# A change to a kernel

A Trainium2 kernel in Tile for eight cores. Each change is traced through the code before it is run; then its result is given, and at the end why.

## The inputs

From the reference program:

~~~python
D_MODEL = 1024
BATCH = 1
SEQ = 1024
DEPTH = 1
MEM_LEN = 256
SSM_WIDTH = D_MODEL // 2
SSM_GROUP = 16
SSM_GROUPS = SSM_WIDTH // SSM_GROUP
SSM_STATE = 64
SSM_LOG_STEP_MIN = math.log(1e-3)
SSM_LOG_STEP_MAX = math.log(1e-1)
GLA_WIDTH = D_MODEL - SSM_WIDTH
GLA_HEADS = 4
GLA_DV = GLA_WIDTH // GLA_HEADS
GLA_DK = GLA_DV // 2
GLA_KEY_WIDTH = GLA_HEADS * GLA_DK
GLA_GATE_RANK = 16
GLA_TAU = 16.0
GLA_CHUNK = 16
MIX_WIDTH = SSM_WIDTH + GLA_WIDTH
IN_COLS = SSM_WIDTH + 2 * GLA_KEY_WIDTH + 2 * GLA_WIDTH + GLA_GATE_RANK
MEM_HEADS = 4
MEM_HEAD_DIM = D_MODEL // MEM_HEADS
D_FF = 4 * D_MODEL
DN_ALPHA = (2.0 * DEPTH) ** 0.25
DN_BETA = (8.0 * DEPTH) ** -0.25
LN_EPS = 1e-5
kernel_name = "hybrid_s5_gla_memxattn_deepnorm"
~~~

The reference program's inputs, by name, type and shape, before any split over the cores:

~~~text
x: bfloat16 [1, 1024, 1024]
mem: bfloat16 [1, 256, 1024]
emb_ln_g: bfloat16 [1024]
emb_ln_b: bfloat16 [1024]
mem_ln_g: bfloat16 [1024]
mem_ln_b: bfloat16 [1024]
w_in: bfloat16 [1, 1024, 2064]
ssm_lam_re: bfloat16 [1, 32, 64]
ssm_lam_im: bfloat16 [1, 32, 64]
ssm_log_step: bfloat16 [1, 32]
ssm_b_re: bfloat16 [1, 32, 64, 16]
ssm_b_im: bfloat16 [1, 32, 64, 16]
ssm_c_re: bfloat16 [1, 32, 16, 64]
ssm_c_im: bfloat16 [1, 32, 16, 64]
ssm_d: bfloat16 [1, 32, 16]
w_glu: bfloat16 [1, 512, 512]
b_glu: bfloat16 [1, 512]
w_gate_up: bfloat16 [1, 16, 256]
b_gate: bfloat16 [1, 256]
gla_norm_g: bfloat16 [1, 512]
w_out: bfloat16 [1, 1024, 1024]
ln1_g: bfloat16 [1, 1024]
ln1_b: bfloat16 [1, 1024]
w_mq: bfloat16 [1, 1024, 1024]
w_mkv: bfloat16 [1, 1024, 2048]
w_mo: bfloat16 [1, 1024, 1024]
ln2_g: bfloat16 [1, 1024]
ln2_b: bfloat16 [1, 1024]
w_ff1: bfloat16 [1, 1024, 4096]
w_ff2: bfloat16 [1, 4096, 1024]
ln3_g: bfloat16 [1, 1024]
ln3_b: bfloat16 [1, 1024]
~~~

## The kernel

This version passes the check below.

~~~python
import math
import ml_dtypes
import numpy as np
import concourse.bass as bass
from concourse import mybir
F32 = mybir.dt.float32
BF16 = mybir.dt.bfloat16
F16 = mybir.dt.float16
U16 = mybir.dt.uint16
ACT = mybir.ActivationFunctionType
ALU = mybir.AluOpType
AX = mybir.AxisListType
ALPHA = 2.0 ** 0.25
EPS = 1e-5
GROUPS = [list(range(8))]
NM = 9 + 128
def input_shard_spec():
    every = ("core_a", "core_b", "hbm")
    grouped = {
        k: (None, every, None) for k in ("ssm_lam_re", "ssm_lam_im", "ssm_d")
    }
    grouped.update(
        {k: (None, every, None, None) for k in ("ssm_b_re", "ssm_b_im", "ssm_c_re", "ssm_c_im")}
    )
    return {
        "x": (None, every, None),
        "w_mkv": (None, None, every),
        "ssm_log_step": (None, every),
        **grouped,
    }
def bc(ap, axis, n):
    a = ap.unsqueeze(axis)
    shape = list(a.shape)
    shape[axis] = n
    return a.to_broadcast(shape)
def kernel(tc, ins, outs):
    nc = tc.nc
    out = outs[0]
    p = np.arange(128)
    ident_np = np.eye(128, dtype=np.float32)
    sel_np = np.zeros((128, 2, 2, 128), np.float32)
    sel_np[p, p // 64, 0, p % 64] = 1
    sel_np[p, p // 64, 1, 64 + p % 64] = 1
    sel_bf = sel_np.reshape(128, 512).astype(ml_dtypes.bfloat16)
    ident_bf = ident_np.astype(ml_dtypes.bfloat16)
    j, i = p[:, None], p[None, :]
    m0 = ((j // 16 == i // 16) & (j <= i)).astype(np.uint16)
    m1 = (j // 16 < i // 16).astype(np.uint16)
    tt, tp = p[None, :], p[:, None]
    def between(lo, hi):
        return ((tp > lo) & (tp <= hi)).astype(np.float32)
    dm = [between(tt // 16 * 16 + 7, tt) - between(tt, tt // 16 * 16 + 7)]
    for s_ in (64, 32, 16):
        rf_ = tt // (2 * s_) * (2 * s_) + s_ - 1
        dm.append(between(rf_, tt) + between(tt, rf_))
    dm += [between(tt * 0 - 1, tt), between(tt, tt * 0 + 127)]
    dm_np = np.concatenate(dm, 1).astype(ml_dtypes.bfloat16)
    cb_np = np.concatenate([ident_bf.view(np.uint16), m0, m1, sel_bf.view(np.uint16)], 1)
    mult = np.concatenate([np.arange(9), 8 * np.arange(128)]).astype(np.float32)
    mult_np = mult[None, :]
    pid_np = (7 - np.arange(8)[None, :] < np.arange(8)[:, None]).astype(np.float32)
    cb_d = nc.inline_tensor(cb_np, name="c_u16")
    mult_d = nc.inline_tensor(mult_np, name="c_mult")
    pid_d = nc.inline_tensor(pid_np, name="c_pid")
    dm_d = nc.inline_tensor(dm_np.view(np.uint16), name="c_dm")
    from contextlib import ExitStack
    with ExitStack() as es:
        cst = es.enter_context(tc.sbuf_pool(name="cst", bufs=1))
        wp = es.enter_context(tc.sbuf_pool(name="wp", bufs=1))
        big = es.enter_context(tc.sbuf_pool(name="big", bufs=5))
        wk = es.enter_context(tc.sbuf_pool(name="wk", bufs=1))
        sm = es.enter_context(tc.sbuf_pool(name="sm", bufs=2))
        ps = es.enter_context(tc.psum_pool(name="ps", bufs=1))
        es_a = ExitStack()
        wa = es_a.enter_context(tc.sbuf_pool(name="wa", bufs=1))
        def bank(dtype=F32, shape=(128, 512)):
            return ps.tile(list(shape), dtype, name="bank", tag="bank", bufs=4)
        def acc1(n, shape=(128, 512)):
            return ps.tile(list(shape), F32, name="acc%d" % n, tag="acc%d" % n, bufs=1)
        def trb(dt=BF16):
            return ps.tile([128, 8, 128], dt, name="trb", tag="trb", bufs=2)
        def after(later, first, sync=False):
            tc.add_manual_dep(later.ins, first.ins.name, mybir.DependencyInfo(
                mybir.DependencyClass.Sync if sync else mybir.DependencyClass.NoSync, mybir.DependencyReason.DATA),
                reason="order")
        zero = cst.tile([128, 512], BF16, name="zero")
        mhalf = cst.tile([128, 4], F32, name="mhalf")
        ones = cst.tile([128, 128], F32, name="ones")
        Sh = wa.tile([128, 2, 2, 132], BF16, name="Sh")
        nc.vector.memset(zero[:], 0.0)
        nc.vector.memset(mhalf[:], -0.5)
        nc.vector.memset(ones[:], 1.0)
        nc.vector.memset(Sh[:, :, :, 0:4], 0.0)
        dummy = cst.tile([128, 1], F32, name="dummy")
        V, G, A, PE = nc.vector, nc.gpsimd, nc.scalar, nc.tensor
        def table(func):
            A.activation(dummy[:], zero[:, 0:1], func)
        def warm(n, t=None):
            t = bank() if t is None else t
            for _ in range(n):
                PE.matmul(t[:], zero[:, 0:128], zero[:], start=True, stop=True)
        vecs = [("emb_ln_g", 8), ("emb_ln_b", 8), ("mem_ln_g", 8), ("mem_ln_b", 8), ("ln1_g", 8),
                ("ln1_b", 8), ("ln2_g", 8), ("ln2_b", 8), ("b_glu", 4), ("gla_norm_g", 4)]
        col, r0 = {}, 0
        prow0 = cst.tile([16, 128], BF16, name="prow0")
        prow1 = cst.tile([56, 128], BF16, name="prow1")
        pload = {}
        for n, (k, m) in enumerate(vecs):
            if n == 2:
                r0 = 32
            col[k] = r0
            src = ins[k]
            src = (src[:] if len(src.shape) == 1 else src[0]).rearrange("(a b) -> a b", b=128)
            pload[k] = ((prow0[r0:r0 + m, :] if n < 2 else prow1[r0 - 32:r0 - 32 + m, :]), src)
            r0 += m
        def load_vec(k, eng):
            return eng.dma_start(out=pload[k][0], in_=pload[k][1])
        x_sb = wa.tile([128, 1024], BF16, name="x_sb")
        lr_b = cst.tile([128, 2], BF16, name="lr_b")
        li_b = cst.tile([128, 2], BF16, name="li_b")
        ls_b = cst.tile([128, 4], BF16, name="ls_b")
        multb = cst.tile([128, NM], F32, name="multb")
        cb = cst.tile([128, 384], U16, name="cb")
        cbs = cst.tile([128, 512], U16, name="cbs")
        bb = cst.tile([128, 2, 2, 16], BF16, name="bb")
        cc0 = cst.tile([64, 2, 64], BF16, name="cc0")
        wgu = cst.tile([17, 256], BF16, name="wgu")
        dsk = cst.tile([128, 1], BF16, name="dsk")
        dmx = cst.tile([128, 6, 128], U16, name="dmx")
        dmat = dmx[:].rearrange("p a b -> p (a b)").bitcast(BF16)
        pidm = cst.tile([128, 8], F32, name="pidm")
        ident = cb[:, 0:128].bitcast(BF16)
        mk = cb[:, 128:384]
        sel = cbs[:].bitcast(BF16).rearrange("p (h a b) -> p h a b", h=2, a=2)
        st_v = "(q a) s -> (a s) q"
        A.dma_start(out=ls_b[:], in_=ins["ssm_log_step"][0:1, :].to_broadcast([128, 4]))
        A.dma_start(out=li_b[:], in_=ins["ssm_lam_im"][0].rearrange(st_v, a=2))
        A.dma_start(out=cb[:, 0:384], in_=cb_d[:, 0:384])
        A.dma_start(out=multb[:], in_=mult_d[0:1, :].to_broadcast([128, NM]))
        nc.sync.dma_start(out=x_sb[:], in_=ins["x"][0])
        nc.sync.dma_start(out=lr_b[:], in_=ins["ssm_lam_re"][0].rearrange(st_v, a=2))
        load_vec("emb_ln_g", nc.sync)
        load_vec("emb_ln_b", nc.sync)
        for ri, sfx in enumerate(("re", "im")):
            G.dma_start(out=bb[:, ri], in_=ins["ssm_b_" + sfx][0].rearrange("(q a) s h -> (a s) q h", a=2))
        w_in = ins["w_in"][0].rearrange("(k p) c -> p k c", p=128)
        win_a = big.tile([128, 8, 1024], BF16, name="win_a", tag="w")
        win_u, win_qk = win_a[:, :, 0:512], win_a[:, :, 512:1024]
        win_b = big.tile([128, 8, 1024], BF16, name="win_b", tag="w")
        win_v, win_r = win_b[:, :, 0:512], win_b[:, :, 512:1024]
        win_g = wp.tile([128, 8, 16], BF16, name="win_g")
        issued = []
        tiny = []
        def load(dst, src):
            d = nc.sync.dma_start(out=dst, in_=src)
            if len(issued) >= 4:
                tc.add_manual_dep(d.ins, issued[-4].ins.name, mybir.DependencyInfo(
                    mybir.DependencyClass.Sync, mybir.DependencyReason.DATA), reason="few loads in flight")
            issued.append(d)
            if tiny:
                tiny.pop(0)()
        def load2(dst, src, n=4):
            w = dst.shape[1] // n
            for h in range(n):
                load(dst[:, h * w:h * w + w], src[:, h * w:h * w + w])
        load2(win_u, w_in[:, :, 0:512], 2)
        for ri, sfx in enumerate(("re", "im")):
            nc.sync.dma_start(out=cc0[:, ri], in_=ins["ssm_c_" + sfx][0].rearrange("g h s -> (g h) s"))
        nc.sync.dma_start(out=win_g[:], in_=w_in[:, :, 2048:2064])
        nc.sync.dma_start(out=wgu[0:16, :], in_=ins["w_gate_up"][0])
        nc.sync.dma_start(out=wgu[16:17, :], in_=ins["b_gate"][0:1, :])
        load2(win_qk, w_in[:, :, 512:1024])
        nc.sync.dma_start(out=dmx[:].rearrange("p a b -> p (a b)"), in_=dm_d[:, :])
        for a in range(2):
            nc.sync.dma_start(out=dsk[a * 64:a * 64 + 64], in_=ins["ssm_d"][0].rearrange("g h -> (g h)").unsqueeze(1))
        tiny += [lambda k=k: load_vec(k, nc.sync) for k, _ in vecs[2:]]
        tiny.append(lambda: nc.sync.dma_start(out=cbs[:], in_=cb_d[:, 384:896]))
        load2(win_v, w_in[:, :, 1024:1536])
        load2(win_r, w_in[:, :, 1536:2048])
        mem_sb = wa.tile([128, 2, 1024], BF16, name="mem_sb")
        load2(mem_sb[:], ins["mem"][0].rearrange("(a p) d -> p a d", p=128), 2)
        wkv = wp.tile([128, 8, 256], BF16, name="wkv")
        load2(wkv[:], ins["w_mkv"][0].rearrange("(k p) c -> p k c", p=128), 2)
        wglu = wp.tile([128, 4, 512], BF16, name="wglu")
        load2(wglu[:], ins["w_glu"][0].rearrange("(k p) c -> p k c", p=128), 2)
        def load_big(src, name, pool=None):
            t = (pool or big).tile([128, 8, 1024], BF16, name=name, tag="w")
            load2(t, src, 8)
            return t
        kp = "(k p) c -> p k c"
        w_out = load_big(ins["w_out"][0].rearrange(kp, p=128), "w_out")
        w_mq = load_big(ins["w_mq"][0].rearrange(kp, p=128), "w_mq")
        w_mo = load_big(ins["w_mo"][0].rearrange(kp, p=128), "w_mo")
        ff1_d = ins["w_ff1"][0].rearrange(kp, p=128)
        ff2_d = ins["w_ff2"][0].rearrange(kp, p=128)
        g3 = cst.tile([128, 1024], BF16, name="g3")
        b3 = cst.tile([128, 1024], BF16, name="b3")
        nc.sync.dma_start(out=g3[0:1, :], in_=ins["ln3_g"][0:1])
        nc.sync.dma_start(out=b3[0:1, :], in_=ins["ln3_b"][0:1])
        def ln_stats(halves):
            st = sm.tile([128, 2, 6], F32, name="ln_st")
            for h in range(2):
                V.bn_stats(st[:, h], halves[h])
            mv = sm.tile([128, 2], F32, name="ln_mv")
            V.bn_aggr(mv[:], st[:].rearrange("p a b -> p (a b)"))
            return mv
        def rstd(dst, var, eps):
            V.tensor_scalar(var, var, eps, None, ALU.add)
            G.tensor_tensor(dst, var, mhalf[:, 0:1], ALU.pow)
        def ln_norm(halves, eps, after=None, dve=False):
            mv = ln_stats(halves)
            rs = sm.tile([128, 2], F32, name="ln_rs")
            rstd(rs[:, 0:1], mv[:, 1:2], eps)
            xh = sm.tile([128, 1024], F16, name="ln_xh")
            if dve:
                after()
                for h in range(2):
                    V.tensor_scalar(xh[:, h * 512:h * 512 + 512], halves[h], mv[:, 0:1], rs[:, 0:1], ALU.subtract, ALU.mult)
                return xh, None
            V.tensor_scalar(rs[:, 1:2], mv[:, 0:1], -1.0, None, ALU.mult)
            A.activation(xh[:, 512:1024], halves[1], ACT.Identity, bias=rs[:, 1:2])
            V.tensor_scalar(xh[:, 0:512], halves[0], mv[:, 0:1], None, ALU.subtract)
            dg = sm.tile([128, 128], F16, name="ln_dg")
            V.tensor_scalar(dg[:], idh[:], rs[:, 0:1], None, ALU.mult)
            return xh, dg[:]
        def to_T(xh, g, b, name, dst=None, split=(0, 2, 4, 6), mid=None):
            xh, dg = xh
            o = {}
            if dg is None:
                t = {e: trb(F16) for e in (True, False) if (split if e else len(split) < 8)}
                for k in range(8):
                    o[k] = t[k in split][:, k, :]
                    PE.transpose(o[k], xh[:, k * 128:(k + 1) * 128], idh[:])
            else:
                t = [ps.tile([128, 4, 128], F32, name="trb", tag="trb", bufs=2) for _ in range(2)]
                for k in range(8):
                    o[k] = t[k % 2][:, k // 2, :]
                    PE.matmul(o[k], xh[:, k * 128:(k + 1) * 128], dg, start=True, stop=True)
            if mid is not None:
                mid()
            h = dst if dst is not None else wk.tile([128, 8, 128], F16, name=name, tag={"h2T": "yT"}.get(name, name))[:]
            for k in range(8):
                gc = pcol[:, col[g] + k:col[g] + k + 1]
                bcl = pcol[:, col[b] + k:col[b] + k + 1]
                if k in split:
                    V.tensor_scalar(h[:, k, :], o[k], gc, bcl, ALU.mult, ALU.add)
                else:
                    A.activation(h[:, k, :], o[k], ACT.Identity, bias=bcl, scale=gc)
            return h
        uT = wk.tile([128, 8, 64], BF16, name="uT")
        kvg = wk.tile([128, 8, 512], F16, name="kvg")
        NU = 256 + 4
        stg = wk.tile([128, 8, NU], BF16, name="stg")
        gR = wk.tile([128, 8, 64], BF16, name="gR")
        NOUT = 4
        OW = 1024 // NOUT
        es1 = ExitStack()
        cc = es1.enter_context(tc.collective(replica_groups=GROUPS, sems=4,
                                             shared_outs=[uT[:], kvg[:], stg[:], gR[:]]))
        sems = cc.sems
        ms = ExitStack()
        ET = mybir.EngineType
        ms.enter_context(tc.manual_schedule(engines={ET.PE, ET.DVE, ET.Activation, ET.Pool, ET.SP}))
        glr = wa.tile([17, 128], F16, name="glr")
        G.memset(glr[:], 1.0)
        EXt = wa.tile([128, 2, 1216], BF16, name="EX")
        CXt = wa.tile([128, 2, 1216], BF16, name="CX")
        rho = wa.tile([128, 2, 2, 128], F32, name="rho")
        G.memset(EXt[:].bitcast(F32), 0.0)
        G.memset(rho[:], 0.0)
        warm(10)
        idh = cst.tile([128, 128], F16, name="idh")
        pcol = cst.tile([128, 96], F32, name="pcol")
        def small(name, shape=(128, 2)):
            return cst.tile(list(shape), F32, name=name)
        lr, li, stp, zr, th, tmp2, thr = (small(n) for n in ("lr", "li", "stp", "zr", "th", "tmp2", "thr"))
        den, t1, t2, nr, fr, fi = (small(n) for n in ("den", "t1", "t2", "nr", "fr", "fi"))
        ste = small("ste", (128, 4))
        MAGIC = 1.5 * 2.0 ** 23
        C1 = 6.28125
        C2 = 2 * math.pi - 6.28125
        mg = wa.tile([128, 2, 9], F32, name="mg")
        def s5_first():
            V.tensor_copy(idh[:], ident)
            V.tensor_copy(lr[:], lr_b[:])
            V.tensor_copy(li[:], li_b[:])
        def s5_scalars():
            A.activation(ste[:], ls_b[:], ACT.Exp)
            stv = ste[:].rearrange("p (q a) -> p q a", a=2)
            for a in range(2):
                V.tensor_copy(stp[a * 64:a * 64 + 64], stv[a * 64:a * 64 + 64, :, a])
            V.tensor_tensor(th[:], li[:], stp[:], ALU.mult)
            V.tensor_tensor(zr[:], lr[:], stp[:], ALU.mult)
            for q in range(2):
                A.activation(mg[:, q], multb[:, 0:9], ACT.Exp, scale=zr[:, q:q + 1])
        pt = bank(BF16, (128, 1024))
        PE.transpose(pt[:, 0:16], prow0[:], ident[0:16, 0:16])
        warm(2)
        xh = ln_norm([x_sb[:, 0:512], x_sb[:, 512:1024]], EPS, after=s5_first, dve=True)
        V.tensor_copy(pcol[:, 0:16], pt[:, 0:16])
        s5_scalars()
        hT = to_T(xh, "emb_ln_g", "emb_ln_b", "hT", split=(2, 6), mid=lambda: warm(4))
        table(ACT.Sin)
        V.tensor_scalar(tmp2[:], th[:], 1.0 / (2 * math.pi), MAGIC, ALU.mult, ALU.add)
        V.tensor_tensor(t1[:], lr[:], lr[:], ALU.mult)
        V.tensor_scalar(tmp2[:], tmp2[:], MAGIC, None, ALU.subtract)
        V.tensor_tensor(t2[:], li[:], li[:], ALU.mult)
        V.scalar_tensor_tensor(thr[:], tmp2[:], -C1, th[:], ALU.mult, ALU.add)
        V.tensor_tensor(den[:], t1[:], t2[:], ALU.add)
        V.scalar_tensor_tensor(thr[:], tmp2[:], -C2, thr[:], ALU.mult, ALU.add)
        V.reciprocal(den[:], den[:])
        V.tensor_scalar(thr[:], thr[:], 1.0 / (2 * math.pi), None, ALU.mult)
        for q in range(2):
            G.tensor_scalar(rho[:, q, :, 1:128], bc(ones[:, 0:127], 1, 2), mg[:, q, 8:9], None, ALU.mult)
        G.memset(CXt[:].bitcast(F32), 0.0)
        qx = wa.tile([128, 2, 2, 128], BF16, name="qx")
        G.memset(qx[:].bitcast(F32), 0.0)
        pid = nc.gpsimd.partition_id()
        G.dma_start(out=pidm[:], in_=pid_d[bass.ds(pid, 1), :].to_broadcast([128, 8]))
        ang = wa.tile([128, 2, 2, NM], F32, name="ang", tag="f2", bufs=5)
        angt = wa.tile([128, 2, 2, NM], F32, name="angt", tag="f2", bufs=5)
        for a in range(2):
            for q in range(2):
                V.tensor_scalar(ang[:, a, q], multb[:], thr[:, q:q + 1], 0.25 * a, ALU.mult, ALU.add)
        V.tensor_scalar(angt[:], ang[:], MAGIC, MAGIC, ALU.add, ALU.subtract)
        V.tensor_tensor(ang[:], ang[:], angt[:], ALU.subtract)
        sc_t = wa.tile([128, 2, 2, NM], F32, name="sc_t")
        pu = [bank(F32, (128, 2, 128)) for _ in range(2)]
        for n, k in enumerate((0, 1, 2, 3, 4, 5, 6, 7)):
            for m in range(4):
                PE.matmul(pu[m // 2][:, m % 2, :], win_u[:, k, m * 128:(m + 1) * 128], hT[:, k, :],
                          start=(n == 0 and m % 2 == 0), stop=(n == 7 and m % 2 == 1), skip_group_check=True)
        A.activation(sc_t[:], ang[:], ACT.Sin, scale=6.2831845)
        uS = wa.tile([128, 8, 64], BF16, name="uS")
        for mh in range(2):
            for par in range(2):
                for a in range(2):
                    src = pu[mh][a * 64:a * 64 + 64].rearrange("p m (t b) -> p m t b", b=2)[:, :, :, 1 - par]
                    dst = uS[par * 64:par * 64 + 64].rearrange("p (m a) t -> p m a t", a=2)[:, 2 * mh:2 * mh + 2, a, :]
                    (V.tensor_copy if mh else A.copy)(dst, src)
        cc.remote_dma_broadcast_einops(uT[:], uS[:], remote_sem=sems[0], rearrange="R p S f -> S p R f")
        cc.wait_inc(sems[0], 16, acquire=[uT[:]])
        pC = bank(BF16, (128, 1024))
        for ri in range(2):
            for g2 in range(2):
                PE.transpose(pC[g2 * 64:g2 * 64 + 64, ri * 64:ri * 64 + 64], cc0[:, ri, :], ident[0:64, 0:64])
        pg = bank(F32, (128, 512))
        for k in range(8):
            PE.matmul(pg[0:16, 0:128], win_g[:, k, :], hT[:, k, :], start=(k == 0), stop=(k == 7))
        Cs = wa.tile([128, 2, 2, 16], F32, name="Cs")
        Cn = wa.tile([128, 2, 2, 16], F32, name="Cn")
        pCv = pC[:, 0:128].rearrange("p (r q a h) -> p r q a h", r=2, q=2, a=2)
        def c_copy(g2):
            pr = slice(g2 * 64, g2 * 64 + 64)
            V.tensor_copy(Cs[pr], pCv[pr, :, :, g2, :])
        PW = wa.tile([128, 2, 2, 9], F32, name="PW")
        V.tensor_tensor(PW[:, 0], sc_t[:, 1, :, 0:9], mg[:], ALU.mult)
        V.tensor_tensor(PW[:, 1], sc_t[:, 0, :, 0:9], mg[:], ALU.mult)
        table(ACT.Softplus)
        ar, ai = PW[:, 0, :, 1], PW[:, 1, :, 1]
        V.tensor_scalar(nr[:], ar, 1.0, None, ALU.subtract)
        V.tensor_tensor(t2[:], ai, li[:], ALU.mult)
        V.tensor_copy(glr[0:16, :], pg[0:16, 0:128])
        V.tensor_tensor(t1[:], nr[:], lr[:], ALU.mult)
        V.tensor_tensor(zr[:], ai, lr[:], ALU.mult)
        c_copy(0)
        V.tensor_tensor(fr[:], t1[:], t2[:], ALU.add)
        V.tensor_tensor(th[:], nr[:], li[:], ALU.mult)
        c_copy(1)
        V.tensor_tensor(fr[:], fr[:], den[:], ALU.mult)
        G.tensor_scalar(Cn[:], Cs[:], -1.0, None, ALU.mult)
        V.tensor_tensor(fi[:], zr[:], th[:], ALU.subtract)
        Bd = wa.tile([128, 2, 2, 16], F32, name="Bd")
        tb = [wa.tile([128, 2, 16], F32, name="tb%d" % n) for n in range(4)]
        frb, fib = bc(fr[:], 2, 16), bc(fi[:], 2, 16)
        V.tensor_tensor(tb[0][:], bb[:, 0], frb, ALU.mult)
        V.tensor_tensor(fi[:], fi[:], den[:], ALU.mult)
        V.tensor_tensor(tb[2][:], bb[:, 1], frb, ALU.mult)
        V.tensor_tensor(tb[1][:], bb[:, 1], fib, ALU.mult)
        V.tensor_tensor(tb[3][:], bb[:, 0], fib, ALU.mult)
        V.tensor_tensor(Bd[:, 0], tb[0][:], tb[1][:], ALU.subtract)
        V.tensor_tensor(Bd[:, 1], tb[2][:], tb[3][:], ALU.add)
        kT = wa.tile([128, 2, 128], BF16, name="kT")
        def qk_half(n, hp, pq):
            c0 = n * 256 + hp * 128
            for k in range(8):
                PE.matmul(pq[:, hp, :], win_qk[:, k, c0:c0 + 128], hT[:, k, :], start=(k == 0), stop=(k == 7))
        pq = bank(F32, (128, 2, 128))
        qk_half(0, 0, pq)
        pG = bank(F32, (128, 512))
        PE.matmul(pG[:, 0:256], glr[:], wgu[:], start=True, stop=True)
        ga = wa.tile([128, 256], F32, name="ga")
        gk = wa.tile([128, 256], F32, name="gk")
        gkh = wa.tile([128, 2, 256], BF16, name="gkh")
        A.activation(ga[:], pG[:, 0:256], ACT.Softplus, scale=-1.0)
        table(ACT.Exp)
        qk_half(0, 1, pq)
        for h2 in range(2):
            sl = slice(h2 * 64, h2 * 64 + 64)
            A.activation(qx[sl, :, h2, :], pq[sl], ACT.Copy, scale=64.0 ** -0.5)
        pq = bank(F32, (128, 2, 128))
        for hp in range(2):
            qk_half(1, hp, pq)
        A.copy(kT[:], pq[:])
        ff1 = [load_big(ff1_d[:, :, 0:1024], "ff1_0")]
        EX, CX = (t[:, :, 0:1152].rearrange("p r (q k c) -> p r q k c", q=2, c=64) for t in (EXt, CXt))
        w1, w2, w3, w4 = (wa.tile([128, 2, 9, 16], F32, name="w%d" % n) for n in range(1, 5))
        def spread(V, w1, w2, dst, ri, s0, nk, a_r, a_i, x0, x1, op, parts=(0, 1)):
            if 0 in parts:
                V.tensor_tensor(w1[:, :, 0:nk], bc(a_r, 3, 16), bc(x0, 2, nk), ALU.mult)
                V.tensor_tensor(w2[:, :, 0:nk], bc(a_i, 3, 16), bc(x1, 2, nk), ALU.mult)
            if 1 not in parts:
                return
            for g2 in range(2):
                pr = slice(g2 * 64, g2 * 64 + 64)
                dv = dst[pr, ri].rearrange("p (q f) -> p q f", q=2)[:, :, s0 * 64:(s0 + nk) * 64]
                dv = dv.rearrange("p q (k c) -> p q k c", c=64)[:, :, :, g2 * 16:g2 * 16 + 16]
                V.tensor_tensor(dv, w1[pr, :, 0:nk], w2[pr, :, 0:nk], op)
        er, ei = PW[:, 0, :, 0:8], PW[:, 1, :, 0:8]
        dd = cst.tile([128, 2, 64], BF16, name="dd")
        for par in range(2):
            G.tensor_scalar(dd[:, par], ident[:, 64 - 64 * par:128 - 64 * par], dsk[:], None, ALU.mult)
        spread(G, w3, w4, CXt, 1, 0, 9, PW[:, 0], PW[:, 1], Cn[:, 1], Cn[:, 0], ALU.add)
        Fq = wa.tile([128, 5, 2, 2, 128], BF16, name="Fq")
        Fk = wa.tile([128, 5, 2, 128], BF16, name="Fk")
        sc = wa.tile([128, 4, 128], BF16, name="sc")
        G.memset(Fq[:, 3].bitcast(F32), 0.0)
        G.memset(Fk[:, 3].bitcast(F32), 0.0)
        cx0 = (CXt, 0, 0, 9, PW[:, 0], PW[:, 1], Cs[:, 0], Cs[:, 1], ALU.subtract)
        spread(G, w3, w4, *cx0)
        spread(V, w1, w2, EXt, 0, 1, 8, er, ei, Bd[:, 0], Bd[:, 1], ALU.subtract)
        WX = wk.tile([128, 2, 4, 2, 128], BF16, name="WX", tag="A8")
        def wx_half(ri, copy):
            t = trb()
            for n in range(8):
                i2, q = n // 2, n % 2
                PE.transpose(t[:, n, :], EX[:, ri, q, 1 + 2 * i2:3 + 2 * i2, :].rearrange("p k c -> p (k c)"), ident)
            copy(WX[:, ri].rearrange("p a b d -> p (a b) d"), t[:])
        wx_half(0, A.copy)
        V.tensor_scalar(gk[:], ga[:], -1.0 / 16, -10.0, ALU.mult, ALU.max)
        V.tensor_copy(gkh[:, 0], gk[:])
        V.tensor_tensor(gkh[:, 1], gk[:], gkh[:, 0], ALU.subtract)
        E = wa.tile([128, 7, 2, 128], BF16, name="E")
        stS = wk.tile([128, NU], BF16, name="stS")
        pB = bank(F32, (128, 2, 2, 128))
        for hp in range(2):
            for n in range(2):
                PE.matmul(pB[:, hp].rearrange("p a b -> p (a b)"), gkh[:, n, hp * 128:hp * 128 + 128], dmat[:, 512:768],
                          start=(n == 0), stop=(n == 1))
        A.activation(E[:, 5:7].rearrange("p a h b -> p h a b"), pB[:], ACT.Exp)
        dB = wa.tile([128, 2], F32, name="dB")
        A.activation(dB[:], pB[:, :, 0, 127], ACT.Exp)
        pv = bank()
        v = wa.tile([128, 4, 128], BF16, name="v")
        def v_part(ks):
            for k in ks:
                PE.matmul(pv[:], hT[:, k, :], win_v[:, k, :], start=(k == 0), stop=(k == 7))
        v_part(range(4))
        spread(V, w1, w2, EXt, 1, 1, 8, er, ei, Bd[:, 1], Bd[:, 0], ALU.add)
        V.tensor_tensor(Fk[:, 4], kT[:], E[:, 6], ALU.mult)
        wx_half(1, A.copy)
        tk = trb()
        for hp in range(2):
            PE.transpose(tk[:, hp, :], Fk[:, 4, hp, :], ident)
        khat = wa.tile([128, 2, 128], BF16, name="khat")
        V.tensor_copy(khat[:], tk[:, 0:2, :])
        V.tensor_copy(stS[:, 256:258], dB[:])
        V.tensor_tensor(stS[:, 258:260], dB[:], stS[:, 256:258], ALU.subtract)
        uj = uT[:].rearrange("p r (c i) -> p i (r c)", i=4)
        cosT = sc_t[:, 1, :, 9:NM]
        sinT = sc_t[:, 0, :, 9:NM]
        z1 = wa.tile([128, 2, 2, 128], F32, name="z1", tag="f2", bufs=5)
        z2 = wa.tile([128, 2, 2, 128], F32, name="z2", tag="f2", bufs=5)
        Z = wa.tile([128, 2, 2, 128], F32, name="Z", tag="f2", bufs=5)
        Sg = wa.tile([128, 2, 2, 128], F32, name="Sg", tag="f2", bufs=5)
        fl = "p a b c -> p (a b c)"
        def px_half(ri):
            pX = bank(F32, (128, 2, 128))
            for q in range(2):
                for i2 in range(4):
                    PE.matmul(pX[:, q, :], WX[:, ri, i2, q, :], uj[:, 3 - i2, :], start=(i2 == 0), stop=(i2 == 3))
            return pX
        pX = px_half(0)
        V.tensor_tensor(z1[:, :, 0], pX[:], cosT, ALU.mult)
        V.tensor_tensor(z2[:, :, 0], pX[:], sinT, ALU.mult)
        v_part(range(4, 8))
        A.copy(v[:].rearrange("p a b -> p (a b)"), pv[:])
        pX = px_half(1)
        V.tensor_tensor(z2[:, :, 1], pX[:], sinT, ALU.mult)
        V.tensor_tensor(z1[:, :, 1], pX[:], cosT, ALU.mult)
        pU = bank(F32, (128, 2, 128))
        for h in range(4):
            hq, o = h // 2, (h % 2) * 64
            PE.matmul(pU[o:o + 64, hq, :], khat[:, hq, o:o + 64], v[:, h, :], start=True, stop=True)
        A.copy(stS[:, 0:256].rearrange("p (a b) -> p a b", a=2), pU[:])
        cc.remote_dma_broadcast_einops(stg[:], stS[:], remote_sem=sems[1], repeat="R p f -> S p R f")
        cc.wait_inc(sems[1], 16, acquire=[stg[:]])
        npid = wk.tile([128, 8], F32, name="npid")
        G.tensor_scalar(npid[:], pidm[:], -1.0, 1.0, ALU.mult, ALU.add)
        wone = wk.tile([128, 2, 8], F32, name="wone")
        G.memset(wone[:], 0.0)
        G.memset(wone[:, :, 0:1], 1.0)
        G.memset(sc[:], 0.0)
        for hp in range(2):
            pD = bank(F32, (128, 4, 128))
            for n in range(2):
                PE.matmul(pD[:].rearrange("p a b -> p (a b)"), gkh[:, n, hp * 128:hp * 128 + 128], dmat[:, 0:512],
                          start=(n == 0), stop=(n == 1))
            A.activation(E[:, 0, hp], pD[:, 0], ACT.Exp)
            A.activation(E[:, 1, hp], pD[:, 0], ACT.Exp, scale=-1.0)
            A.activation(E[:, 2:5, hp], pD[:, 1:4], ACT.Exp)
        pK = bank(F32, (128, 4, 2, 64))
        for dl in range(4):
            for par in range(2):
                for n in range(4):
                    ri, q = n // 2, n % 2
                    PE.matmul(pK[:, dl, par, :], EX[:, ri, q, 2 * dl + par:2 * dl + par + 2, :].rearrange("p k c -> p (k c)"),
                              CX[:, ri, q, 0, :], start=(n == 0), stop=(n == 3 and dl > 0))
                if dl == 0:
                    PE.matmul(pK[:, 0, par, :], ident, dd[:, par], start=False, stop=True)
        KD = wa.tile([128, 4, 128], BF16, name="KD")
        A.copy(KD[:].rearrange("p a b -> p (a b)"), pK[:].rearrange("p a b c -> p (a b c)"))
        msum = wk.tile([128, 2], F32, name="msum")
        mmv = wk.tile([128, 2, 2], F32, name="mmv")
        mrs = wk.tile([128, 2], F32, name="mrs")
        mxh = [sm.tile([128, 1024], F16, name="ln_xh") for _ in range(2)]
        A.activation(mxh[0][:], mem_sb[:, 0], ACT.Copy, accum_out=msum[:, 0:1])
        A.activation(mxh[0][:], mem_sb[:, 0], ACT.Square, accum_out=msum[:, 1:2])
        pr_ = bank()
        for k in range(8):
            PE.matmul(pr_[:], hT[:, k, :], win_r[:, k, :], start=(k == 0), stop=(k == 7))
        r_sb = wa.tile([128, 512], F32, name="r_sb", tag="x_sb")
        A.copy(r_sb[:], pr_[:])
        table(ACT.Gelu_apprx_tanh)
        ff1.append(load_big(ff1_d[:, :, 1024:2048], "ff1_1"))
        pt = bank(BF16, (128, 1024))
        PE.transpose(pt[:, 0:56], prow1[:], ident[0:56, 0:56])
        G.tensor_tensor(Fq[:, 0], qx[:], bc(E[:, 0], 2, 2), ALU.mult)
        G.tensor_tensor(Fk[:, 0], kT[:], E[:, 1], ALU.mult)
        for n, s in enumerate((64, 32, 16)):
            cv = "p a (c t) -> p a c t"
            for hp in range(2):
                qv = Fq[:, 1 + n, hp].rearrange(cv, t=2 * s)[:, :, :, s:2 * s]
                xv = qx[:, hp].rearrange(cv, t=2 * s)[:, :, :, s:2 * s]
                ev = bc(E[:, 2 + n, hp].rearrange("p (c t) -> p c t", t=2 * s)[:, :, s:2 * s], 1, 2)
                G.tensor_tensor(qv, xv, ev, ALU.mult)
            def left(t):
                return t.rearrange(cv, t=2 * s)[:, :, :, 0:s]
            G.tensor_tensor(left(Fk[:, 1 + n]), left(kT[:]), left(E[:, 2 + n]), ALU.mult)
        V.tensor_tensor(Z[:, :, 0], z1[:, :, 0], z2[:, :, 1], ALU.add)
        V.tensor_tensor(Z[:, :, 1], z1[:, :, 1], z2[:, :, 0], ALU.subtract)
        V.tensor_tensor_scan(Sg[:].rearrange(fl), rho[:].rearrange(fl), Z[:].rearrange(fl), 0.0, ALU.mult, ALU.add)
        py = acc1(1, (128, 4, 128))
        for dl in range(4):
            PE.matmul(py[:, dl:4, :], KD[:, dl, :], uj[:, 0:4 - dl, :], start=(dl == 0), stop=False,
                      skip_group_check=True)
        V.tensor_tensor(Fq[:, 4], qx[:], bc(E[:, 5], 2, 2), ALU.mult)
        A.copy(pcol[:, 32:88], pt[:, 0:56])
        dall = wk.tile([128, 2, 8], F32, name="dall")
        wcum = wk.tile([128, 2, 8], F32, name="wcum")
        V.memset(dall[:, :, 0:1], 0.0)
        V.tensor_tensor(z1[:], Sg[:], bc(cosT, 2, 2), ALU.mult)
        V.tensor_tensor(z2[:], Sg[:], bc(sinT, 2, 2), ALU.mult)
        for a in range(2):
            V.tensor_tensor(dall[:, a, 1:8], stg[:, 7:0:-1, 256 + a], stg[:, 7:0:-1, 258 + a], ALU.add)
        V.tensor_tensor(Sh[:, :, 0, 4:132], z1[:, :, 0], z2[:, :, 1], ALU.subtract)
        V.tensor_tensor(dall[:, :, 1:8], dall[:, :, 1:8], bc(npid[:, 0:7], 1, 2), ALU.max)
        V.tensor_tensor(Sh[:, :, 1, 4:132], z1[:, :, 1], z2[:, :, 0], ALU.add)
        V.tensor_tensor_scan(wcum[:].rearrange("p a b -> p (a b)"), dall[:].rearrange("p a b -> p (a b)"),
                             wone[:].rearrange("p a b -> p (a b)"), 0.0, ALU.mult, ALU.add)
        V.tensor_scalar(mmv[:, 0], msum[:], 1.0 / 1024, None, ALU.mult)
        V.tensor_tensor(wcum[:], wcum[:], bc(pidm[:], 1, 2), ALU.mult)
        V.tensor_tensor(mrs[:, 0:1], mmv[:, 0, 0:1], mmv[:, 0, 0:1], ALU.mult)
        for m in range(4):
            for n in range(4):
                ri, q = n // 2, n % 2
                PE.matmul(py[:, m, :], CX[:, ri, q, 2 * m + 1:2 * m + 3, :].rearrange("p k c -> p (k c)"),
                          Sh[:, q, ri, 3:131], start=False, stop=(n == 3), skip_group_check=True)
        gS = wa.tile([128, 8, 64], BF16, name="gS")
        A.activation(gS[:].rearrange("p s (c j) -> p j (s c)", j=4), py[:], ACT.Gelu_apprx_tanh)
        cc.remote_dma_broadcast_einops(gR[:], gS[:], remote_sem=sems[2], rearrange="R p S f -> S p R f")
        cc.wait_inc(sems[2], 16, acquire=[gR[:]])
        p0 = bank(F32, (128, 4, 128))
        for hp in range(2):
            hs = slice(2 * hp, 2 * hp + 2)
            PE.matmul(p0[:, hs, :], Fk[:, 0, hp, :], Fq[:, 0, hp], start=True, stop=True)
        p1 = bank(F32, (128, 4, 128))
        PE.matmul(p1[:].rearrange("p a b -> p (a b)"), zero[:, 0:128], Fq[:, 0].rearrange("p a b c -> p (a b c)"),
                  start=True, stop=False, skip_group_check=True)
        for hp in range(2):
            hs = slice(2 * hp, 2 * hp + 2)
            PE.matmul(p1[0:64, hs, 64:128], Fk[:, 1, hp, 0:64], Fq[:, 1, hp, :, 64:128], start=False, stop=True,
                      skip_group_check=True)
        for hp in range(2):
            hs = slice(2 * hp, 2 * hp + 2)
            for c in range(2):
                a = 64 * c
                PE.matmul(p1[a:a + 32, hs, a + 32:a + 64], Fk[:, 2, hp, a:a + 32], Fq[:, 2, hp, :, a + 32:a + 64],
                          start=False, stop=True, skip_group_check=True)
            for c in range(4):
                a = 32 * c
                PE.matmul(p1[a:a + 32, hs, a:a + 32], Fk[:, 3, hp, a:a + 32], Fq[:, 3, hp, :, a:a + 32],
                          start=False, stop=True, skip_group_check=True)
        us = wk.tile([128, 7, 256], BF16, name="us", tag="A8")
        for hp in range(2):
            for b in range(7):
                src, dst, w = stg[:, b, hp * 128:hp * 128 + 128], us[:, b, hp * 128:hp * 128 + 128], wcum[:, hp, 7 - b:8 - b]
                if b >= 5:
                    A.activation(dst, src, ACT.Copy, scale=w)
                else:
                    V.tensor_scalar(dst, src, w, None, ALU.mult)
        V.tensor_tensor(mmv[:, 0, 1:2], mmv[:, 0, 1:2], mrs[:, 0:1], ALU.subtract)
        V.copy_predicated(sc[:], bc(mk[:, 0:128], 1, 4), p0[:])
        V.tensor_scalar(mmv[:, 0, 1:2], mmv[:, 0, 1:2], 0.0, EPS, ALU.max, ALU.add)
        V.copy_predicated(sc[:], bc(mk[:, 128:256], 1, 4), p1[:])
        bgh = wk.tile([128, 4], F32, name="bgh")
        V.tensor_scalar(bgh[:], pcol[:, col["b_glu"]:col["b_glu"] + 4], 0.5, None, ALU.mult)
        gn = cst.tile([128, 4], F32, name="gn")
        V.tensor_scalar(gn[:], pcol[:, col["gla_norm_g"]:col["gla_norm_g"] + 4], 0.5 / ALPHA, None, ALU.mult)
        table(ACT.Exp)
        rt = wa.tile([128, 512], F32, name="rt", tag="f2", bufs=5)
        sr = wa.tile([128, 4, 128], F32, name="sr", tag="f2", bufs=5)
        mst = sm.tile([128, 2, 6], F32, name="ln_st")
        for h in range(2):
            V.bn_stats(mst[:, h], mem_sb[:, 1, h * 512:h * 512 + 512])
        V.bn_aggr(mmv[:, 1], mst[:].rearrange("p a b -> p (a b)"))
        po = bank(F32, (128, 4, 128))
        for h in range(4):
            hp = h // 2
            for b in range(7):
                PE.matmul(po[:, h, :], Fq[:, 4, hp, h % 2], us[:, b, hp * 128:(hp + 1) * 128],
                          start=(b == 0 and h == 0), stop=False, skip_group_check=True)
        for h in range(4):
            PE.matmul(po[:, h, :], sc[:, h, :], v[:, h, :], start=False, stop=True, skip_group_check=True)
        pgt = bank(F32, (128, 4, 128))
        for m in range(4):
            dst = pgt[:, m, :].rearrange("p (t a) -> p a t", a=2)
            for jh in range(2):
                for par in range(2):
                    PE.matmul(dst[:, jh], sel[:, jh, par, :], gR[:, 2 * m + par, :], start=(par == 0), stop=(par == 1))
        gT = wa.tile([128, 4, 128], BF16, name="gT", tag="gkh")
        gth = wa.tile([128, 4, 128], F32, name="gth", tag="f2", bufs=5)
        yT = wk.tile([128, 8, 128], F16, name="yT")
        ssq = sm.tile([128, 4], F32, name="ssq")
        rso = sm.tile([128, 4], F32, name="rso")
        junk = wa.tile([128, 128], F32, name="junk")
        for h in range(4):
            A.activation(junk[:], po[:, h, :], ACT.Square, accum_out=ssq[:, h:h + 1])
        A.activation(rt[:], r_sb[:], ACT.Tanh, scale=0.5)
        V.tensor_scalar(mmv[:, 1, 1:2], mmv[:, 1, 1:2], EPS, None, ALU.add)
        V.tensor_copy(gT[:], pgt[:])
        V.tensor_scalar(rso[:], ssq[:], 1.0 / 128, EPS, ALU.mult, ALU.add)
        G.tensor_tensor(rso[:], rso[:], mhalf[:], ALU.pow)
        G.tensor_tensor(mrs[:], mmv[:, :, 1], mhalf[:, 0:2], ALU.pow)
        G.tensor_scalar(mxh[0][:], mem_sb[:, 0], mmv[:, 0, 0:1], mrs[:, 0:1], ALU.subtract, ALU.mult)
        pgl = bank(F32, (128, 4, 128))
        for m in range(4):
            for k in range(4):
                PE.matmul(pgl[:, m, :], wglu[:, k, m * 128:(m + 1) * 128], gT[:, k, :], start=(k == 0), stop=(k == 3))
        V.scalar_tensor_tensor(sr[:].rearrange("p a b -> p (a b)"), rt[:], 1.0, r_sb[:], ALU.add, ALU.mult)
        pgs = wa.tile([128, 4, 128], F32, name="pgs", tag="f2", bufs=5)
        A.activation(pgs[:], pgt[:], ACT.Copy, scale=0.5 / ALPHA)
        for m in range(4):
            A.activation(gth[:, m, :], pgl[:, m, :], ACT.Tanh, bias=bgh[:, m:m + 1], scale=0.5)
        nb1 = wk.tile([128, 1], F32, name="nb1")
        o2 = wa.tile([128, 4, 128], BF16, name="o2", tag="gk")
        for h in range(4):
            V.scalar_tensor_tensor(o2[:, h, :], po[:, h, :], rso[:, h:h + 1], sr[:, h, :], ALU.mult, ALU.mult)
        V.tensor_scalar(nb1[:], mmv[:, 1, 0:1], mrs[:, 1:2], -1.0, ALU.mult, ALU.mult)
        A.activation(mxh[1][:], mem_sb[:, 1], ACT.Identity, bias=nb1[:], scale=mrs[:, 1:2])
        V.scalar_tensor_tensor(yT[:, 0:4], gth[:], 1.0, pgs[:], ALU.add, ALU.mult)
        def res_start(resT, n=0):
            a = [acc1(hf) for hf in range(2)]
            warm(n, a[0])
            for hf in range(2):
                for r in range(4):
                    PE.matmul(a[hf][:, r * 128:r * 128 + 128], resT[:, hf * 4 + r, :], ident, start=(r == 0),
                              stop=False, skip_group_check=True)
            return a
        y1a = res_start(hT, 2)
        to = trb()
        for h in range(4):
            PE.transpose(to[:, h, :], o2[:, h, :], ident)
        for h in range(4):
            V.tensor_scalar(yT[:, 4 + h, :], to[:, h, :], gn[:, h:h + 1], None, ALU.mult)
        mT = wk.tile([128, 8, 256], F16, name="mT", tag="mT")
        def project(a, actT, w_of, nk, late=4, mid={}):
            ks = list(range(nk))
            order = [(k, hf) for k in ks[:-late] for hf in range(2)]
            order += [(k, hf) for hf in range(2) for k in ks[-late:]]
            for n, (k, hf) in enumerate(order):
                if n in mid:
                    mid[n]()
                PE.matmul(a[hf][:], actT[:, k, :], w_of(k)[:, hf * 512:hf * 512 + 512], start=False,
                          stop=(k == ks[-1]), skip_group_check=True)
            return [a[0][:], a[1][:]]
        es_a.close()
        big2 = es.enter_context(tc.sbuf_pool(name="big2", bufs=3, reuse_waits="tile"))
        for a in (2, 3):
            ff1.append(load_big(ff1_d[:, :, a * 1024:(a + 1) * 1024], "ff1_%d" % a, big2))
        ff2 = [load_big(ff2_d[:, a * 8:(a + 1) * 8, :], "ff2_%d" % a, big2 if a == 0 else None) for a in range(4)]
        mem_T = lambda a, split: to_T((mxh[a], None), "mem_ln_g", "mem_ln_b", None,
                                      dst=mT[:, :, a * 128:a * 128 + 128], split=split)
        y1 = project(y1a, yT, lambda k: w_out[:, k, :], 8, mid={4: lambda: mem_T(1, (0, 2, 4, 6)), 8: lambda: mem_T(0, (0, 2, 4, 6))})
        kvS = wk.tile([128, 512], F16, name="kvS")
        pkv = bank(F32, (128, 2, 256))
        def mem_kv(a):
            for m in range(2):
                for k in range(8):
                    PE.matmul(pkv[:, m, a * 128:a * 128 + 128], wkv[:, k, m * 128:(m + 1) * 128],
                              mT[:, k, a * 128:a * 128 + 128], start=(k == 0), stop=(k == 7))
        onesb = cst.tile([1, 128], BF16, name="onesb")
        V.memset(onesb[:], 1.0)
        def rows_out(dst):
            t = [bank(), bank()]
            for hf in range(2):
                PE.matmul(t[hf][:], onesb[:], dst[0:1, hf * 512:hf * 512 + 512], start=True, stop=True)
            return t
        def rows_in(dst, t):
            for hf in range(2):
                (V.tensor_copy if hf else A.copy)(dst[:, hf * 512:hf * 512 + 512], t[hf][:])
        mem_kv(1)
        mem_kv(0)
        rows = []
        xh1 = ln_norm(y1, EPS / ALPHA ** 2)
        A.copy(kvS[:], pkv[:].rearrange("p a b -> p (a b)"))
        cc.remote_dma_broadcast_einops(kvg[:], kvS[:], remote_sem=sems[3], repeat="R p f -> S p R f")
        cc.wait_inc(sems[3], 16, acquire=[kvg[:]])
        h1T = to_T(xh1, "ln1_g", "ln1_b", "h1T", mid=lambda: rows.extend(rows_out(g3)))
        mqT = wk.tile([128, 8, 128], F16, name="mqT")
        pT = wk.tile([128, 4, 2, 128], F16, name="pT", tag="pT")
        oT = wk.tile([128, 8, 128], F16, name="oT", tag="hT")
        vm = wk.tile([128, 2, 1024], F16, name="vm", tag="mT")
        isc = 256.0 ** -0.5
        pqs, pss, pes = [], [], []
        def mq(g):
            pq = bank(F32, (128, 4, 128))
            for k in range(8):
                for m in range(4):
                    c0 = (g * 4 + m) * 128
                    PE.matmul(pq[:, m, :], w_mq[:, k, c0:c0 + 128], h1T[:, k, :], start=(k == 0 and m == 0),
                              stop=(k == 7 and m == 3), skip_group_check=True)
            A.copy(mqT[:, 4 * g:4 * g + 4], pq[:])
        def scores(g):
            t = bank(F32, (128, 2, 256))
            for h2 in range(2):
                h = g * 2 + h2
                for m in range(2):
                    PE.matmul(t[:, h2, :], mqT[:, 2 * h + m, :], kvg[:, h, m * 256:(m + 1) * 256],
                              start=(m == 0), stop=(m == 1))
            mx = sm.tile([128, 2], F32, name="mx")
            V.tensor_reduce(mx[:], t[:], AX.X, ALU.max)
            V.tensor_scalar(mx[:], mx[:], -isc, None, ALU.mult)
            pe = sm.tile([128, 2, 256], F16, name="pe")
            sums = sm.tile([128, 2], F32, name="sums")
            for h2 in range(2):
                A.activation(pe[:, h2], t[:, h2], ACT.Exp, bias=mx[:, h2:h2 + 1], scale=isc,
                             accum_out=sums[:, h2:h2 + 1])
            return pe, sums
        def norm(g, pe, sums):
            V.reciprocal(sums[:], sums[:])
            for h2 in range(2):
                V.tensor_scalar(pe[:, h2], pe[:, h2], sums[:, h2:h2 + 1], None, ALU.mult)
        def probs(g, pe, sums):
            t = bank(F16, (128, 4, 128))
            for n in range(4):
                PE.transpose(t[:, n, :], pe[:, n // 2, (n % 2) * 128:(n % 2) * 128 + 128], idh[:])
            (V.tensor_copy if g else A.copy)(pT[:, 2 * g:2 * g + 2].rearrange("p a b c -> p (a b) c"), t[:, 0:4])
        def av(g):
            pov = bank(F32, (128, 4, 128))
            for n in range(4):
                h, m = 2 * g + n // 2, n % 2
                for mt in range(2):
                    c0 = h * 256 + m * 128
                    PE.matmul(pov[:, n, :], vm[:, mt, c0:c0 + 128], pT[:, h, mt, :], start=(mt == 0), stop=(mt == 1))
            A.activation(oT[:, 4 * g:4 * g + 4], pov[:], ACT.Copy, scale=1.0 / ALPHA)
        mq(0)
        mq(1)
        s0 = scores(0)
        s1 = scores(1)
        for mt in range(2):
            t = trb(F16)
            for n in range(8):
                r, m = 4 + n // 2, n % 2
                PE.transpose(t[:, n, :], kvg[:, r, m * 256 + mt * 128:m * 256 + mt * 128 + 128], idh[:])
            (V.tensor_copy if mt else A.copy)(vm[:, mt], t[:].rearrange("p a b -> p (a b)"))
        y2a = res_start(h1T, 3)
        norm(0, *s0)
        norm(1, *s1)
        probs(0, *s0)
        probs(1, *s1)
        av(0)
        av(1)
        rows_in(g3, rows)
        y2 = project(y2a, oT, lambda k: w_mo[:, k, :], 8)
        rows = rows_out(b3)
        warm(5)
        h2T = to_T(ln_norm(y2, EPS / ALPHA ** 2), "ln2_g", "ln2_b", "h2T")
        rows_in(b3, rows)
        hid = wk.tile([128, 32, 128], BF16, name="hid", tag="A8")
        for g in range(8):
            pf = bank(F32, (128, 4, 128))
            for k in range(8):
                for m in range(4):
                    f = g * 4 + m
                    PE.matmul(pf[:, m, :], ff1[f // 8][:, k, (f % 8) * 128:(f % 8) * 128 + 128], h2T[:, k, :],
                              start=(k == 0 and m == 0), stop=(k == 7 and m == 3), skip_group_check=True)
            rl = sm.tile([128, 4, 128], BF16, name="rl")
            A.activation(rl[:], pf[:], ACT.Relu, scale=ALPHA ** -0.5)
            V.tensor_tensor(hid[:, g * 4:g * 4 + 4], rl[:], rl[:], ALU.mult)
        y3 = project(res_start(h2T), hid, lambda k: ff2[k // 8][:, k % 8, :], 32, late=8)
        ms.close()
        es1.close()
        ogt = big.tile([128, NOUT, 8, OW], BF16, name="ogt", tag="w")
        with tc.collective(replica_groups=GROUPS, sems=NOUT, shared_outs=[ogt[:]]) as cc2:
            mv = ln_stats(y3)
            rs = sm.tile([128, 2], F32, name="ln_rs")
            rstd(rs[:, 0:1], mv[:, 1:2], EPS / ALPHA ** 2)
            xg = wk.tile([128, 1024], F32, name="xg", tag="mT")
            cols = [slice(n * OW, (n + 1) * OW) for n in range(NOUT)]
            src = [y3[n * OW // 512][:, n * OW % 512:n * OW % 512 + OW] for n in range(NOUT)]
            fo = wk.tile([128, NOUT, OW], BF16, name="fo", tag="pT")
            def scaled(n):
                V.scalar_tensor_tensor(xg[:, cols[n]], src[n], mv[:, 0:1], g3[:, cols[n]], ALU.subtract, ALU.mult)
            def send(n):
                V.scalar_tensor_tensor(fo[:, n], xg[:, cols[n]], rs[:, 0:1], b3[:, cols[n]], ALU.mult, ALU.add)
                cc2.remote_dma_broadcast_einops(ogt[:, n], fo[:, n], remote_sem=cc2.sems[n], repeat="R p f -> S p R f")
                cc2.wait_inc(cc2.sems[n], 16, acquire=[ogt[:, n]])
                nc.sync.dma_start(out=out[0].rearrange("(r p) f -> p r f", r=8)[:, :, cols[n]], in_=ogt[:, n])
            scaled(0)
            send(0)
            for n in range(1, NOUT):
                scaled(n)
                send(n)
~~~

## The check

Each version is built for the chip and then run in the instruction-level simulator with its race detector on. The run must end, and the outputs must be finite and agree with the reference within bounds. A version can fail by a data race, a semaphore race, a deadlock, NaN or inf, wrong values, a read of memory that it has not written, or a refusal by the build. The simulator fills memory that was never written with NaN and refuses most reads of bytes that still belong to an earlier tile. Tile gives a tile its slot at its first write; tiles of one tag take their slots in the order in which the code first writes them, while other ready work may be reordered; a deadlock over slots is found when the kernel is built.

## Change 1, to the kernel above

~~~diff
--- before.py
+++ after.py
@@ -698,7 +698,13 @@
         big2 = es.enter_context(tc.sbuf_pool(name="big2", bufs=3, reuse_waits="tile"))
         for a in (2, 3):
             ff1.append(load_big(ff1_d[:, :, a * 1024:(a + 1) * 1024], "ff1_%d" % a, big2))
-        ff2 = [load_big(ff2_d[:, a * 8:(a + 1) * 8, :], "ff2_%d" % a, big2 if a == 0 else None) for a in range(4)]
+        ff2 = [load_big(ff2_d[:, a * 8:(a + 1) * 8, :], "ff2_%d" % a, big2 if a == 0 else None) for a in range(2)]
+        ff2 += [big.tile([128, 8, 1024], BF16, name="ff2_%d" % a, tag="w") for a in (2, 3)]
+        for hf in range(2):
+            cs = slice(hf * 512, hf * 512 + 512)
+            for a in (2, 3):
+                for n in range(4):
+                    load(ff2[a][:, 2 * n:2 * n + 2, cs], ff2_d[:, a * 8 + 2 * n:a * 8 + 2 * n + 2, cs])
         mem_T = lambda a, split: to_T((mxh[a], None), "mem_ln_g", "mem_ln_b", None,
                                       dst=mT[:, :, a * 128:a * 128 + 128], split=split)
         y1 = project(y1a, yT, lambda k: w_out[:, k, :], 8, mid={4: lambda: mem_T(1, (0, 2, 4, 6)), 8: lambda: mem_T(0, (0, 2, 4, 6))})
@@ -808,27 +814,49 @@
             rl = sm.tile([128, 4, 128], BF16, name="rl")
             A.activation(rl[:], pf[:], ACT.Relu, scale=ALPHA ** -0.5)
             V.tensor_tensor(hid[:, g * 4:g * 4 + 4], rl[:], rl[:], ALU.mult)
-        y3 = project(res_start(h2T), hid, lambda k: ff2[k // 8][:, k % 8, :], 32, late=8)
+        y3 = project(res_start(h2T), hid, lambda k: ff2[k // 8][:, k % 8, :], 32, late=16)
         ms.close()
         es1.close()
-        ogt = big.tile([128, NOUT, 8, OW], BF16, name="ogt", tag="w")
-        with tc.collective(replica_groups=GROUPS, sems=NOUT, shared_outs=[ogt[:]]) as cc2:
+        rg = big.tile([128, 8, 512], BF16, name="rg", tag="w")
+        ogt = big.tile([128, 8192], BF16, name="ogt", tag="w")
+        o0 = ogt[:, 0:4096].rearrange("p (r f) -> p r f", r=8)
+        o1 = ogt[:, 4096:8192].rearrange("p (n r f) -> p n r f", n=2, r=8)
+        sg = wk.tile([128, 8, 8], F32, name="sg")
+        with tc.collective(replica_groups=GROUPS, sems=4, shared_outs=[rg[:], o1, sg[:]]) as cc2:
+            yr = wk.tile([128, 512], BF16, name="yr", tag="kvS")
+            c = A.copy(yr[:], y3[0])
+            after(c, issued[-4], sync=True)
+            cc2.remote_dma_broadcast_einops(rg[:], yr[:], remote_sem=cc2.sems[0], repeat="R p f -> S p R f")
             mv = ln_stats(y3)
-            rs = sm.tile([128, 2], F32, name="ln_rs")
+            rs = wk.tile([128, 8], F32, name="rs8")
             rstd(rs[:, 0:1], mv[:, 1:2], EPS / ALPHA ** 2)
-            xg = wk.tile([128, 1024], F32, name="xg", tag="mT")
-            cols = [slice(n * OW, (n + 1) * OW) for n in range(NOUT)]
-            src = [y3[n * OW // 512][:, n * OW % 512:n * OW % 512 + OW] for n in range(NOUT)]
-            fo = wk.tile([128, NOUT, OW], BF16, name="fo", tag="pT")
-            def scaled(n):
-                V.scalar_tensor_tensor(xg[:, cols[n]], src[n], mv[:, 0:1], g3[:, cols[n]], ALU.subtract, ALU.mult)
-            def send(n):
-                V.scalar_tensor_tensor(fo[:, n], xg[:, cols[n]], rs[:, 0:1], b3[:, cols[n]], ALU.mult, ALU.add)
-                cc2.remote_dma_broadcast_einops(ogt[:, n], fo[:, n], remote_sem=cc2.sems[n], repeat="R p f -> S p R f")
-                cc2.wait_inc(cc2.sems[n], 16, acquire=[ogt[:, n]])
-                nc.sync.dma_start(out=out[0].rearrange("(r p) f -> p r f", r=8)[:, :, cols[n]], in_=ogt[:, n])
-            scaled(0)
-            send(0)
-            for n in range(1, NOUT):
-                scaled(n)
-                send(n)
+            xg = wk.tile([128, 512], F32, name="xg", tag="mT")
+            fo = wk.tile([128, 2, 256], BF16, name="fo", tag="pT")
+            for n in range(2):
+                cs = slice(n * 256, n * 256 + 256)
+                V.scalar_tensor_tensor(xg[:, cs], y3[1][:, cs], mv[:, 0:1], g3[:, 512 + n * 256:768 + n * 256],
+                                       ALU.subtract, ALU.mult)
+            V.tensor_scalar(rs[:, 1:2], mv[:, 0:1], rs[:, 0:1], -1.0, ALU.mult, ALU.mult)
+            cc2.remote_dma_broadcast_einops(sg[:], rs[:], remote_sem=cc2.sems[1], repeat="R p f -> S p R f")
+            od = out[0].rearrange("(r p) f -> p r f", r=8)
+            for n in range(2):
+                cs = slice(n * 256, n * 256 + 256)
+                V.scalar_tensor_tensor(fo[:, n], xg[:, cs], rs[:, 0:1], b3[:, 512 + n * 256:768 + n * 256],
+                                       ALU.mult, ALU.add)
+                cc2.remote_dma_broadcast_einops(o1[:, n], fo[:, n], remote_sem=cc2.sems[2 + n], repeat="R p f -> S p R f")
+            cc2.wait_inc(cc2.sems[0], 16, acquire=[rg[:]])
+            cc2.wait_inc(cc2.sems[1], 16, acquire=[sg[:]])
+            for n in range(2):
+                cc2.wait_inc(cc2.sems[2 + n], 16, acquire=[o1[:, n]])
+                nc.sync.dma_start(out=od[:, :, 512 + n * 256:768 + n * 256], in_=o1[:, n])
+            tn = wk.tile([128, 8, 512], F16, name="tn", tag="A8")
+            for r2 in range(4):
+                for r in (2 * r2, 2 * r2 + 1):
+                    if r2 == 0:
+                        V.tensor_scalar(tn[:, r], rg[:, r], sg[:, r, 0:1], sg[:, r, 1:2], ALU.mult, ALU.add)
+                    else:
+                        A.activation(tn[:, r], rg[:, r], ACT.Identity, bias=sg[:, r, 1:2], scale=sg[:, r, 0:1])
+                rr = slice(2 * r2, 2 * r2 + 2)
+                V.tensor_tensor(o0[:, rr], tn[:, rr], bc(g3[:, 0:512], 1, 2), ALU.mult)
+                V.tensor_tensor(o0[:, rr], o0[:, rr], bc(b3[:, 0:512], 1, 2), ALU.add)
+                nc.sync.dma_start(out=od[:, rr, 0:512], in_=o0[:, rr])
~~~

### Trace

**1. The diff, hunk by hunk.**
- Loads: `ff2` is built with `load_big` for a = 0, 1. `ff2_2` and `ff2_3` become plain `big` tiles of tag "w", filled by 16 `load` calls in column halves.
- Projection: the last `project` goes from `late=8` to `late=16` (banks acc0, acc1).
- Output tiles: `rg` (8192 B) and `ogt` (16384 B) both take tag "w"; `sg` is new in `wk`. `shared_outs` becomes `rg`, `o1`, `sg`; there are still 4 semaphores.
- First half: `yr` (tag kvS) copies `y3[0]` behind a manual dependency and is broadcast raw.
- Statistics: `rs` changes from `sm` [128,2] to `wk` [128,8], name "rs8", and is broadcast into `sg`.
- Second half: `xg`, `fo`, two sends on sems 2 and 3, two output DMAs.
- Receivers normalise `rg` through `tn` (tag A8) into `o0`, with four output DMAs.

**2. Does the new load loop cover both tiles?** For hf=0, a=2, n=0 the destination is rows 0:2, columns 0:512, and the source rows are 16:18. For hf=0, a=3, n=3 it is rows 6:8 from 30:32. The last trip, hf=1, a=3, n=3, takes columns 512:1024 of the same rows. That is 2·2·4 = 16 loads, each 2×512, covering both 8×1024 tiles exactly once.

**3. Can the slots deadlock?** Tag "w" of `big` has 5 slots: win_a, win_b, w_out, w_mq, w_mo. Then ff1_0 and ff1_1 replace win_a and win_b, and ff2_1, ff2_2, ff2_3 follow w_out, w_mq, w_mo. The first writes of ff2_2 and ff2_3 keep that order.
The second hf=0 group waits for `w_mo`, last read by `y2 = project(...)`, so the later ff2_2 loads on SP wait with it. The y2 projection needs w_mo, loaded long before, and `oT`, not these loads. No cycle closes. `rg` and `ogt` then take the slots of ff1_0 and ff1_1, last read by FF groups 0 to 3.

**4. Does `late=16` keep the sums?** `order` is k=0..15 with both halves (32 matmuls), then hf=0 for k=16..31, then hf=1 for k=16..31. Each half gets 32 terms, with `stop` at k=31. acc0 and acc1 are separate banks, opened by `res_start`. The sums are unchanged, and `y3[0]` needs only the hf=0 columns of ff2_2 and ff2_3.

**5. Can `after(c, issued[-4], sync=True)` hang?** The last four loads are hf=1, a=3, n=0..3, so `issued[-4]` is n=0 of that group. It waits only for the earlier loads and the slot of step 3, and never for `yr`. The argument order matches `load`: the later instruction first, then the earlier name. No cycle.

**6. PSUM sharing.** `A.copy(yr[:], y3[0])` and `bn_stats` on `y3[0]` both read acc0. The Trainium skill's PSUM page makes even two reads of one bank by ACT and DVE a collision, but Tile serialises same-bank accesses by two engines within a tensor. acc1 is another bank. This closes.

**7. Space.** Summed with 32-byte padding: cst 12800, wp 8448, big 81920, sm 9216. `wk` held 38880 and grows by 256 (`sg`) + 32 (`rs8`) to 39168. `wa` is about 60672, larger than big2's 49152. The total is 12800 + 8448 + 81920 + 9216 + 39168 + 60672 = 212224 B, against 208 KiB = 212992 B: 768 B remain. The limit is stated as approximate, so this is tight but fits. The reused tags do not grow: yr 1024 in kvS 1024, xg 2048 in mT 4096, fo 1024 in pT 2048, tn 8192 in A8 8192.

**8. Semaphores.** Sem 0 serves rg, sem 1 sg, sems 2 and 3 the two o1 parts. Each is used by one broadcast and one `wait_inc(..., 16, ...)`, as in the four former pieces. No semaphore is shared by two transfers.

**9. Who writes the bytes each broadcast reads?**
- `yr[:]`: all 512 columns, by `A.copy`.
- `fo[:, n]`: 256 columns each, written just before its send.
- `rs[:]`: the tile is `wk.tile([128, 8], F32, name="rs8")`. Its writers are `rstd(rs[:, 0:1], ...)`, whose Pool `pow` writes column 0, and `V.tensor_scalar(rs[:, 1:2], ...)`, which writes column 1. No other line writes it.

The send is `cc2.remote_dma_broadcast_einops(sg[:], rs[:], ..., repeat="R p f -> S p R f")`, with f = 8. It reads 32 bytes per partition, of which 8 are written; columns 2 to 7, 24 bytes per partition, have no writer.

**10. Could older bytes make those columns defined?** "rs8" is a tag of its own in `wk`; no earlier tile has that tag, and `wk` stays open to the end, so no closed pool lends it bytes. There is no memset of `rs`. The old tile had an unwritten column 1 too, but only `rs[:, 0:1]` was read, so that case does not excuse this one. The other broadcast sources are whole: `stS` gets 0:256, 256:258 and 258:260 of its 260 columns, and `kvS` is written in full.

**11. Does it matter that only `sg[:, r, 0:1]` and `sg[:, r, 1:2]` are used?** The output values never see columns 2 to 7, so the results would stay finite. The DMA itself still reads never-written memory, which the simulator holds as NaN, and the check lists such a read as a failure. The read happens on every core and every schedule.

**12. Remaining arithmetic.** `rs[:,1]` is mean·rstd·(−1), so rg·rstd + `rs[:,1]` is the normalised value. For r2=0 VectorE does this from SBUF with two [P,1] fp32 scalars; for r2=1..3 ScalarE does it with bias and scale pointers. `bc(g3[:, 0:512], 1, 2)` has shape [128,2,512], matching `tn[:, rr]`. The slices of g3 and b3 for the second half, 512:768 and 768:1024, match `od`. `o0` occupies elements 0:4096 and `o1` 4096:8192, so the local writes and the remote ones are disjoint. Values are right within bf16 rounding.

**13. Weighing.** Loads, slots, order, semaphores and arithmetic close; the space margin is narrow but positive. The certain fault is the broadcast of all eight columns of `rs` with two written. The forecast is a stop at that transfer for reading unwritten memory. The remaining chance of a pass lies in the check letting a DMA carry unused NaN words.

Verdict before the run: it reads memory that it has not written, or goes out of bounds (chance of passing: 15 in 100).

### Result

The version read memory that it had not written, or went out of bounds.

~~~text
concourse.bass_interp.WorkerFailure: Worker process crashed during simulation: 1 (exit code 1), 6 (exit code 1), 8 (exit code 1)
Worker 1 raised RuntimeError: Attempt to read data for sbuf tensor rs8_1708 (id: 177) accessed memory that's partially uninitialized
(The other workers' errors are in this exception's `raised`, and on stderr.)
~~~

## Trying a fix

Step 9 found this fault: `rs8_1708` (id 177), reported by worker 1, is the tile `rs`, sent in eight columns with only two written. A repair must define columns 2 to 7 before the send, or leave them out of the send. A memset of `rs` defines them and keeps the broadcast's shape and size.

~~~diff
--- before.py
+++ after.py
@@ -830,4 +830,5 @@
             mv = ln_stats(y3)
             rs = wk.tile([128, 8], F32, name="rs8")
+            V.memset(rs[:], 0.0)
             rstd(rs[:, 0:1], mv[:, 1:2], EPS / ALPHA ** 2)
             xg = wk.tile([128, 512], F32, name="xg", tag="mT")
~~~

The memset comes before `rstd` and the write of `rs[:, 1:2]`, and Tile orders those overlapping writes and the send after it. Every byte of `rs` is then defined, and columns 0 and 1 keep their values. No tile, semaphore or byte of space is added, so the total of step 7 stands. The remaining risk is a fault hidden behind the crash, in the reuse of tag "w" or in the raw first half, whose slots, order and arithmetic hold on reading. Chance of passing: 85 in 100.

The patched version passed the check.

The run confirms that defining `rs` columns 2 to 7 removes the refused read and that nothing behind it fails the check; the patched version was not run on a chip. The broadcast now carries written bytes only. Only the broadcast reads the columns that the memset alone defines, and no line reads them in `sg`, so the program computes the same values and the patch only quiets the check. It adds one VectorE write before `rstd`, and keeps every part of the change. The code shows no other source that is sent partly written.

## Why change 1 failed

The rule comes from the check, which counts a read of unwritten memory as a failure whether or not the values are used. Before the change `rs` was [128, 2] with column 1 unwritten, but only `rs[:, 0:1]` was read and no transfer took the tile.

On a chip the stray 24 bytes would land in `sg` columns 2 to 7, which no line reads. By the code this fault is therefore the checker's objection only; no chip run was made.

The trace in hindsight. Step 9 decided it, and steps 10 and 11 closed the ways out; all three hold.

Step 7's total of 212224 B was not recounted here; the message is no space refusal, and the patched version, which adds no tile, builds and passes. That pass also settles the slot, semaphore and arithmetic doubts for the simulator.

To carry over. When a small tile is widened and sent whole by a broadcast, list the columns its writers fill against the columns the transfer reads; columns that no receiver uses still count as read by this check.
